# A change to a kernel

A Trainium2 kernel in Tile. Each change is traced through the code before it is run; then its result is given, and at the end why.

## The inputs

From the reference program:

~~~python
D_MODEL = 2048
BATCH = 1
SEQ = 256
DEPTH = 1
DEC_BATCH = 1
DEC_SEQ = 64
PAST_LEN = 256
CHUNK = 64
D_POOL = D_MODEL // 2
POOL_WINDOWS = (2, 4, 8, 16)
N_POOL_GROUPS = len(POOL_WINDOWS)
POOL_GC = D_POOL // N_POOL_GROUPS
POOL_HIST = max(POOL_WINDOWS) - 1
HEAD_DIM = 64
N_HEADS = (D_MODEL - D_POOL) // HEAD_DIM
N_KV_HEADS = 4
GROUP = N_HEADS // N_KV_HEADS
WINDOW = 128
WIN_CHUNKS = WINDOW // CHUNK
D_Q = N_HEADS * HEAD_DIM
D_KV = N_KV_HEADS * HEAD_DIM
D_IN = D_POOL + D_Q + 2 * D_KV
D_FF = ((8 * D_MODEL + 3 * 256 - 1) // (3 * 256)) * 256
EPS = 1e-6
NEG = -1e30
kernel_name = "hymba_pool_swa_sink_stream_step"
_drawn_inputs = setup_inputs
def setup_inputs(seed: int = 0) -> dict:
    key = jax.random.key(seed)
    ks = jax.random.split(key, 20)
    n = jax.random.normal
    f32 = jnp.float32
    def gain(k):
        return 1.0 + 0.02 * n(k, (DEPTH, D_MODEL), f32)
    return {
        "x_prompt": n(ks[0], (BATCH, SEQ, D_MODEL), f32),
        "x_sample": n(ks[1], (DEC_BATCH, DEC_SEQ, D_MODEL), f32),
        "cache_k": n(ks[2], (DEPTH, DEC_BATCH, WINDOW, N_KV_HEADS, HEAD_DIM), f32),
        "cache_v": n(ks[3], (DEPTH, DEC_BATCH, WINDOW, N_KV_HEADS, HEAD_DIM), f32),
        "state_pool": n(ks[4], (DEPTH, DEC_BATCH, POOL_HIST, D_POOL), f32),
        "g_mix_pre": gain(ks[5]),
        "w_in": n(ks[6], (DEPTH, D_MODEL, D_IN), f32) * D_MODEL ** -0.5,
        "pool_w": n(ks[7], (DEPTH, N_POOL_GROUPS, POOL_GC, POOL_GC), f32) * POOL_GC ** -0.5,
        "pool_scale": 1.0 + 0.02 * n(ks[8], (DEPTH, D_POOL), f32),
        "attn_sinks": 0.5 * n(ks[9], (DEPTH, N_HEADS), f32),
        "w_out": n(ks[10], (DEPTH, D_MODEL, D_MODEL), f32) * D_MODEL ** -0.5,
        "g_mix_post": gain(ks[11]),
        "g_ffn_pre": gain(ks[12]),
        "w_gate": n(ks[13], (DEPTH, D_MODEL, D_FF), f32) * D_MODEL ** -0.5,
        "w_up": n(ks[14], (DEPTH, D_MODEL, D_FF), f32) * D_MODEL ** -0.5,
        "w_down": n(ks[15], (DEPTH, D_FF, D_MODEL), f32) * D_FF ** -0.5,
        "g_ffn_post": gain(ks[16]),
    }
def setup_inputs(seed=0):
    import zlib
    import numpy as np
    out = dict(_drawn_inputs(seed))
    spreads = {}
    factors = {'g_mix_pre': 2.74,
     'pool_scale': 3.675,
     'attn_sinks': 64.0,
     'g_mix_post': 3.53,
     'g_ffn_pre': 3.482,
     'g_ffn_post': 18.075}
    for name, (base, spread) in spreads.items():
        noise = np.random.default_rng([zlib.crc32(name.encode()), seed]).standard_normal(out[name].shape)
        drawn = base * np.exp(spread * noise) if base else spread * noise
        out[name] = __import__('jax').numpy.asarray(drawn.astype(out[name].dtype))
    for name, factor in factors.items():
        out[name] = (out[name] * factor).astype(out[name].dtype)
    return out
~~~

## The kernel

This version passes the check below.

~~~python
import itertools
from contextlib import ExitStack
import numpy as np
import concourse.bass as bass
import concourse.tile as tile
from concourse import mybir
from concourse.masks import make_identity
from concourse._compat import with_exitstack
F32 = mybir.dt.float32
F32R = mybir.dt.float32r
AF = mybir.ActivationFunctionType
ALU = mybir.AluOpType
AX = mybir.AxisListType
TAIL = ((0, 1, "v"), (1, 2, "g"), (3, 1, "g"), (4, 2, "p"), (6, 2, "p"), (8, 2, "v"), (10, 1, "p"), (11, 1, "p"), (12, 2, "g"), (14, 2, "v"))
LNEXP = "natural_log_exp_and_others"
P = 128
D = 2048
KT = D // P
NPR = 256
NSA = 64
T = NPR + NSA
CH = 64
HIST = 15
UW = HIST + NPR + HIST + NSA
USA = HIST + NPR + HIST
FF = 5632
NFF = FF // P
NH = NFF // 2
EPS = 1e-6
AHEAD = 2
LEAD = 2
WINS = (2, 4, 8, 16)
C_PRE, C_POST, C_FPRE, C_FPOST, C_PSC, C_SINK, C_CNT = 0, 16, 32, 48, 64, 72, 80
NPAR = C_CNT + 64
@with_exitstack
def trunk_kernel(ctx, tc, xT, wkv, wi, wo, wgu, wg, wu, wd, pw, par, ckT, cv, spT, yT, okT, ovT, ocv, ou):
    nc = tc.nc
    top = ctx.enter_context(tc.tile_pool(name="top", bufs=1))
    wp = ctx.enter_context(tc.tile_pool(name="wp", bufs=3))
    big = ctx.enter_context(tc.tile_pool(name="big", bufs=1))
    ps = ctx.enter_context(tc.tile_pool(name="ps", bufs=4, space=bass.MemoryType.PSUM))
    tmp = ctx.enter_context(tc.tile_pool(name="tmp", bufs=2))
    def bank(tag, name):
        return ps.tile([P, 512], F32, tag=tag, name=name)
    def split(raw, n, name, eng):
        hi = wp.tile([P, 1024], F32R, tag="whi", name=f"hi_{name}")
        (eng.copy if eng is nc.scalar else eng.tensor_copy)(hi[:, :n], raw[:, :n])
        lo = wp.tile([P, 1024], F32R, tag="wlo", name=f"lo_{name}")
        nc.vector.tensor_tensor(lo[:, :n], raw[:, :n], hi.bitcast(F32)[:, :n], op=ALU.subtract)
        return hi, lo
    raws, turn = [(wp, "wraw", 3)], itertools.count()
    def chunk(src, kc, name, eng=nc.scalar):
        w = src.shape[2]
        n = kc * w
        pool, tag, bufs = raws[next(turn) % len(raws)]
        raw = pool.tile([P, 1024], F32, tag=tag, name=f"raw_{name}", bufs=bufs)
        nc.sync.dma_start(raw[:, :n].rearrange("p (k w) -> p k w", k=kc), src)
        hi, lo = split(raw, n, name, eng)
        return (hi[:, :n].rearrange("p (k w) -> p k w", k=kc),
                lo[:, :n].rearrange("p (k w) -> p k w", k=kc))
    def mm3(out, wh, wl, xh, xl, start, stop):
        nc.tensor.matmul(out, wh, xh, start=start, stop=False)
        nc.tensor.matmul(out, wh, xl, start=False, stop=False)
        nc.tensor.matmul(out, wl, xh, start=False, stop=stop)
    nc.scalar.preload_act_table_set(LNEXP)
    pr = top.tile([P, NPAR], F32, name="pr")
    nc.scalar.dma_start(pr, par)
    ident = top.tile([P, P], F32, name="ident")
    make_identity(nc, ident)
    ones = top.tile([P, P], F32, name="ones")
    nc.vector.memset(ones, 1.0)
    eps = top.tile([P, 1], F32, name="eps")
    nc.vector.memset(eps, EPS)
    def keep_warm(n, name):
        w = bank("a", f"warm_{name}")
        for _ in range(n):
            nc.tensor.matmul(w[:, :P], ones, ones, start=True, stop=True)
    def col(base, i):
        return pr[:, base + i : base + i + 1]
    def rstd(parts, name):
        ss = bank("a", f"ss_{name}")
        for i, q in enumerate(parts):
            nc.tensor.matmul(ss[:, :T], ones, q, start=(i == 0), stop=(i == len(parts) - 1))
        ln = tmp320(f"ln_{name}", "sq")
        nc.scalar.activation(ln, ss[:, :T], AF.Ln, bias=eps, scale=1.0 / D)
        v = tmp320(f"v_{name}")
        nc.vector.tensor_scalar(v, ss[:, :T], 1.0 / D, EPS, op0=ALU.mult, op1=ALU.add)
        y0 = ln
        nc.scalar.activation(y0, ln, AF.Exp, scale=-0.5)
        nc.vector.scalar_tensor_tensor(v, v, -0.5, y0, op0=ALU.mult, op1=ALU.mult)
        nc.vector.tensor_tensor(v, v, y0, op=ALU.mult)
        r = top.tile([P, T], F32, name=f"r_{name}", tag="r")
        nc.vector.scalar_tensor_tensor(r, v, 1.5, y0, op0=ALU.add, op1=ALU.mult)
        return r
    def scaled_split(hi, lo, src, g):
        nc.scalar.activation(hi, src, AF.Copy, scale=g)
        nc.vector.scalar_tensor_tensor(lo, src, g, hi.bitcast(F32), op0=ALU.mult, op1=ALU.subtract)
    def tmp320(name, tag="ev", bufs=3):
        return tmp.tile([P, T], F32, tag=tag, name=name, bufs=bufs)
    x = big.tile([P, KT, T], F32, tag="C", name="x")
    h1 = [big.tile([P, 2, 4, T], F32R, tag=f"A{i}", name=f"h1_{i}") for i in range(4)]
    def h1s(k):
        return h1[k // 4][:, 0, k % 4, :], h1[k // 4][:, 1, k % 4, :]
    keep_warm(9, "0")
    kv = [bank("g", f"kv_{m}") for m in range(4)]
    for k0, n in ((0, 1), (1, 1)) + tuple((k, 2) for k in range(2, KT, 2)):
        nc.sync.dma_start(x[:, k0 : k0 + n, :], xT[:, k0 : k0 + n, :])
        for k in range(k0, k0 + n):
            nc.scalar.activation(h1s(k)[0], x[:, k, :], AF.Copy, scale=col(C_PRE, k))
        wh, wl = chunk(wkv[:, k0 : k0 + n, :], n, f"kv{k0}", eng=nc.vector if k0 == 0 else nc.scalar)
        for k in range(k0, k0 + n):
            hh, hl = h1s(k)
            nc.vector.scalar_tensor_tensor(hl, x[:, k, :], col(C_PRE, k), hh.bitcast(F32),
                                           op0=ALU.mult, op1=ALU.subtract)
            for i, (ws, xs) in enumerate(((wh, hh), (wh, hl), (wl, hh))):
                for m in range(4):
                    nc.tensor.matmul(kv[m][:, :T], ws[:, k - k0, m * P : (m + 1) * P], xs,
                                     start=k == 0 and i == 0, stop=k == KT - 1 and i == 2)
    acc = top.tile([P, T], F32, name="acc0", tag="acc")
    for k in range(KT):
        if k == 0:
            nc.gpsimd.tensor_tensor(acc, x[:, 0, :], x[:, 0, :], op=ALU.mult)
        else:
            sq = tmp320(f"sqx{k}", "sq")
            nc.gpsimd.tensor_tensor(sq, x[:, k, :], x[:, k, :], op=ALU.mult)
            nc.gpsimd.tensor_tensor(acc, acc, sq, op=ALU.add)
    actx = ExitStack()
    at = actx.enter_context(tc.tile_pool(name="at", bufs=1))
    def gemm(specs, xs, evac, tag="g", kt=KT, ck=8, between=(), accs=None, first=True, last=True):
        accs = accs or [bank(tag[i % len(tag)], f"acc_{s[1]}") for i, s in enumerate(specs)]
        for c0 in range(0, kt, ck):
            n = min(ck, kt - c0)
            parts = [chunk(src(c0, n), n, f"{nm}_{c0}") for src, nm in specs]
            for step in between[c0 // ck : c0 // ck + 1]:
                for fn in step:
                    fn()
            for i, (wh, wl) in enumerate(parts):
                for k in range(n):
                    xh, xl = xs(c0 + k)
                    mm3(accs[i][:, :T], wh[:, k, :], wl[:, k, :], xh, xl,
                        first and c0 + k == 0, last and c0 + k == kt - 1)
        for i in range(len(specs)):
            evac(i, accs[i])
    q = big.tile([P, 2, 5, 8, CH], F32R, tag="C", name="q")
    def win(m):
        return lambda c, n: wi[m, :, c : c + n, :]
    def q_evac(i):
        def evac(_, acc):
            z = tmp320(f"z_{i}")
            nc.vector.tensor_tensor(z, acc[:, :T], r0, op=ALU.mult)
            zc = z.rearrange("p (c n) -> p c n", n=CH)
            nc.scalar.copy(q[:, 0, :, i, :], zc)
            nc.vector.tensor_tensor(q[:, 1, :, i, :], zc, q.bitcast(F32)[:, 0, :, i, :], op=ALU.subtract)
        return evac
    def q_tile(i, tag="g", between=()):
        gemm([(win(i), f"q{i}")], h1s, q_evac(i), tag=tag, between=between)
    first_q = {}
    def q_first(i):
        gemm([(win(i), f"q{i}")], h1s, lambda _, acc: first_q.update({i: acc}), tag="a")
    q_first(0)
    r0 = rstd([acc], "0")
    q_first(1)
    kT = at.tile([P, 2, 2, 512], F32R, name="kT")
    kraw = at.tile([P, 2, P], F32, name="kraw", tag="win", bufs=2)
    nc.sync.dma_start(kraw, ckT)
    cvr = at.tile([P, 2, 2, CH], F32, name="cvr", tag="win", bufs=2)
    nc.sync.dma_start(cvr, cv)
    nc.vector.memset(kT.bitcast(F32)[:, :, :, 448:512], 0.0)
    nc.scalar.copy(kT[:, 0, :, 320:448], kraw)
    nc.vector.tensor_tensor(kT[:, 1, :, 320:448], kraw, kT.bitcast(F32)[:, 0, :, 320:448], op=ALU.subtract)
    nc.scalar.dma_start(okT[:, :, 128:192], kraw[:, :, 64:128])
    nc.scalar.dma_start(ocv, cvr[:, 1])
    nsink = at.tile([P, 8], F32, name="nsink")
    nc.vector.tensor_scalar(nsink, pr[:, C_SINK : C_SINK + 8], -1.0, None, op0=ALU.mult)
    kvf = at.tile([P, 4, T], F32, name="kvf", tag="dd")
    kf, vf = kvf[:, 0:2, :], kvf[:, 2:4, :]
    for a in range(2):
        nc.vector.tensor_tensor(kf[:, a, :], kv[a][:, :T], r0, op=ALU.mult)
        nc.scalar.copy(kT[:, 0, a, :T], kf[:, a, :])
        nc.vector.tensor_tensor(kT[:, 1, a, :T], kf[:, a, :], kT.bitcast(F32)[:, 0, a, :T], op=ALU.subtract)
    for a in range(2):
        nc.vector.tensor_tensor(vf[:, a, :], kv[2 + a][:, :T], r0, op=ALU.mult)
    nc.scalar.dma_start(okT[:, :, 0:128], kf[:, :, 128:256])
    nc.scalar.dma_start(okT[:, :, 192:256], kf[:, :, 256:320])
    nc.scalar.dma_start(ovT, vf[:, :, 128:320])
    halves = (slice(0, CH), slice(CH, P))
    vb = big.tile([P, 7, 2, 2, P], F32R, tag="X", name="vb")
    for e in range(2):
        nc.gpsimd.memset(vb.bitcast(F32)[halves[e], :, :, :, halves[1 - e]], 0.0)
        for c in range(2):
            nc.scalar.copy(vb[halves[e], 5 + c, 0, :, halves[e]], cvr[halves[e], c])
            nc.vector.tensor_tensor(vb[halves[e], 5 + c, 1, :, halves[e]], cvr[halves[e], c],
                                    vb.bitcast(F32)[halves[e], 5 + c, 0, :, halves[e]], op=ALU.subtract)
    flat = kvf.rearrange("p m t -> p (m t)")
    for w in range(-1, 5):
        n = P if w < 4 else CH
        vt = bank("a", f"vt_{w}")
        for a in range(2):
            t0 = (2 + a) * T + CH * w
            nc.tensor.transpose(vt[:n, a * P : (a + 1) * P], flat[:, t0 : t0 + n], ident)
        vv = vt[:, : 2 * P].rearrange("p (a f) -> p a f", a=2)
        for e in range(2):
            if 0 <= w + e <= 4:
                src = vv[halves[e], :, halves[e]]
                nc.scalar.copy(vb[halves[e], w + e, 0, :, halves[e]], src)
                nc.vector.tensor_tensor(vb[halves[e], w + e, 1, :, halves[e]], src,
                                        vb.bitcast(F32)[halves[e], w + e, 0, :, halves[e]], op=ALU.subtract)
    for i in range(2):
        q_evac(i)(0, first_q[i])
    u = {}
    def u_group(g):
        ug = at.tile([P, 2, UW], F32, tag="u", name=f"u_{g}", bufs=2)
        u[g] = ug
        nc.gpsimd.memset(ug[:, :, 0:HIST], 0.0)
        nc.sync.dma_start(ug[:, :, HIST + NPR : USA], spT[:, 2 * g : 2 * g + 2, :])
    def u_tile(i, between=()):
        ug = u[i // 2][:, i % 2, :]
        def evac(_, acc):
            nc.vector.tensor_tensor(ug[:, HIST : HIST + NPR], acc[:, :NPR], r0[:, :NPR], op=ALU.mult)
            nc.vector.tensor_tensor(ug[:, USA:UW], acc[:, NPR:T], r0[:, NPR:T], op=ALU.mult)
        gemm([(win(8 + i), f"u{i}")], h1s, evac, between=between)
    M = [big.tile([P, 2, 4, T], F32R, tag=f"B{i}", name=f"M_{i}") for i in range(4)]
    chunks = (
        (0, 0, 0, (0,)),
        (64, 0, 0, (0, 1)),
        (128, 0, 0, (0, 1, 2)),
        (192, 0, 64, (1, 2, 3)),
        (256, 256, 0, (4, 5, 6)),
    )
    def attend_s(c, a):
        q0, w0, v0, blocks = chunks[c]
        nb = len(blocks)
        vs = slice(v0, v0 + CH * nb)
        nm = f"{c}_{a}"
        S = []
        for e in range(2):
            s = bank("a", f"S_{nm}_{e}")
            S.append(s.rearrange("p (j n) -> p j n", j=2))
            rows = slice(64 * e, 64 * e + 64)
            for j in range(2):
                i0 = 4 * a + 2 * j
                lh, ll = (q[rows, hl, c, i0 : i0 + 2, :].rearrange("p i n -> p (i n)") for hl in range(2))
                kh, kl = (kT[rows, hl, a, w0 : w0 + 256] for hl in range(2))
                o = s[:, 256 * j : 256 * j + 256]
                nc.tensor.matmul(o, lh, kh, start=True, stop=False)
                nc.tensor.matmul(o, lh, kl, start=False, stop=False)
                nc.tensor.matmul(o, ll, kh, start=False, stop=True)
        st = at.tile([P, 5, 4], F32, tag="st", name=f"st_{nm}", bufs=2)
        mx, ng, den, sk = st[:, 0], st[:, 1], st[:, 2], st[:, 3]
        ns = nsink[:, 4 * a : 4 * a + 4]
        pt = at.tile([P, 2, 3, 2, CH], F32, tag="P", name=f"P_{nm}", bufs=2)
        for e in range(2):
            nc.vector.reduce_max(mx[:, 2 * e : 2 * e + 2], S[e][:, :, vs], axis=AX.X)
        nc.vector.scalar_tensor_tensor(ng, mx, -0.125, ns, op0=ALU.mult, op1=ALU.min)
        nc.vector.tensor_tensor(sk, ng, ns, op=ALU.subtract)
        for e in range(2):
            for j in range(2):
                g = 2 * e + j
                nc.scalar.activation(pt[:, j, :nb, e, :], S[e][:, j, vs].rearrange("p (n k) -> p n k", k=CH),
                                     AF.Exp, bias=ng[:, g : g + 1], scale=0.125, accum_out=den[:, g : g + 1])
        nc.scalar.activation(sk, sk, AF.Exp)
        nc.vector.tensor_tensor(den, den, sk, op=ALU.add)
        nc.vector.reciprocal(den, den)
        for e in range(2):
            for j in range(2):
                g = 2 * e + j
                nc.vector.tensor_scalar(pt[:, j, :nb, e, :], pt[:, j, :nb, e, :], den[:, g : g + 1], None,
                                        op0=ALU.mult)
        return pt
    def attend_t(c, a, pt):
        nb = len(chunks[c][3])
        tp = at.tile([P, 2, 3, 256], F32R, tag="PT", name=f"PT_{c}_{a}")
        flat_p = pt.rearrange("p j n e k -> p j n (e k)")
        for b0 in range(0, nb, 2):
            m = min(2, nb - b0)
            tb = bank("a", f"T_{c}_{a}_{b0}")
            for b in range(m):
                for j in range(2):
                    o = 256 * b + P * j
                    nc.tensor.transpose(tb[:, o : o + P], flat_p[:, j, b0 + b, :], ident)
            src = tb[:, : 256 * m].rearrange("p (b n) -> p b n", b=m)
            nc.scalar.copy(tp[:, 0, b0 : b0 + m, :], src)
            nc.vector.tensor_tensor(tp[:, 1, b0 : b0 + m, :], src, tp.bitcast(F32)[:, 0, b0 : b0 + m, :],
                                    op=ALU.subtract)
        return tp
    def attend_o(c, a, tp):
        q0, _, _, blocks = chunks[c]
        O = bank("a", f"O_{c}_{a}")
        for b, t in enumerate(blocks):
            vh, vl = (vb[:, t, hl, a, :] for hl in range(2))
            nc.tensor.matmul(O[:, :256], vh, tp[:, 0, b, :], start=(b == 0), stop=False)
            nc.tensor.matmul(O[:, :256], vh, tp[:, 1, b, :], start=False, stop=False)
            nc.tensor.matmul(O[:, :256], vl, tp[:, 0, b, :], start=False, stop=(b == len(blocks) - 1))
        mh, ml = (M[2 + a][:, hl, :, q0 : q0 + CH] for hl in range(2))
        ov = O[:, :256].rearrange("p (i n) -> p i n", i=4)
        nc.scalar.copy(mh, ov)
        nc.vector.tensor_tensor(ml, ov, mh.bitcast(F32), op=ALU.subtract)
    sums = {}
    def pool_win(i):
        g = i // 2
        w = WINS[g]
        s, lo = u[g][:, i % 2, :], 0
        for step in (1, 2, 4, 8):
            if step >= w:
                break
            last = 2 * step == w
            s2 = at.tile([P, UW], F32, tag="sum" if last else "win", name=f"win_{i}_{step}", bufs=2)
            lo += step
            nc.gpsimd.tensor_tensor(s2[:, lo:], s[:, lo:], s[:, lo - step : UW - step], op=ALU.add)
            s = s2
        sums[i] = s
    def pool_prep(g):
        ug = u[g]
        gs = slice(2 * g, 2 * g + 2)
        nc.scalar.dma_start(ou[:, gs, 0:HIST], ug[:, :, NPR : NPR + HIST])
        nc.scalar.dma_start(ou[:, gs, HIST:], ug[:, :, UW - HIST : UW])
        wh, wl = chunk(pw[g], 2, f"pw{g}")
        cnt = pr[:, C_CNT + 16 * g : C_CNT + 16 * g + 16]
        dd = at.tile([P, 2, 2, T], F32R, tag="dd", name=f"dd_{g}")
        for k in range(2):
            s, uk = sums[2 * g + k], ug[:, k, :]
            a, b = HIST + 16, HIST + NPR
            nc.vector.tensor_tensor(s[:, HIST:a], s[:, HIST:a], cnt, op=ALU.mult)
            nc.vector.tensor_tensor(s[:, HIST:a], s[:, HIST:a], uk[:, HIST:a], op=ALU.subtract)
            for r in (slice(a, b), slice(USA, UW)):
                nc.vector.scalar_tensor_tensor(s[:, r], s[:, r], 1.0 / WINS[g], uk[:, r],
                                               op0=ALU.mult, op1=ALU.subtract)
            for r, o in ((slice(HIST, b), slice(0, NPR)), (slice(USA, UW), slice(NPR, T))):
                nc.scalar.copy(dd[:, 0, k, o], s[:, r])
                nc.vector.tensor_tensor(dd[:, 1, k, o], s[:, r], dd.bitcast(F32)[:, 0, k, o], op=ALU.subtract)
        return g, wh, wl, dd
    def pool_mm(g, wh, wl, dd):
        for o in range(2):
            acc = bank("a", f"po_{g}_{o}")
            for k in range(2):
                sl = slice(o * P, o * P + P)
                mm3(acc[:, :T], wh[:, k, sl], wl[:, k, sl], dd[:, 0, k, :], dd[:, 1, k, :], k == 0, k == 1)
            i = 2 * g + o
            mh, ml = M[i // 4][:, 0, i % 4, :], M[i // 4][:, 1, i % 4, :]
            nc.scalar.activation(mh, acc[:, :T], AF.Copy, scale=col(C_PSC, i))
            nc.vector.scalar_tensor_tensor(ml, acc[:, :T], col(C_PSC, i), mh.bitcast(F32),
                                           op0=ALU.mult, op1=ALU.subtract)
    state = {}
    def st_s(c, a):
        return lambda: state.update({(c, a): attend_s(c, a)})
    def st_t(c, a):
        return lambda: state.update({(c, a): attend_t(c, a, state[c, a])})
    def st_o(c, a):
        return lambda: attend_o(c, a, state[c, a])
    def st_prep(g):
        return lambda: state.update({g: pool_prep(g)})
    def st_mm(g):
        return lambda: pool_mm(*state[g])
    def unit(n):
        cur = [(c, a) for a in range(2) for c in range(5)]
        first = [st_t(*cur[n - 1])] if 0 < n <= len(cur) else []
        first += [st_s(*cur[n])] if n < len(cur) else []
        return [first, [st_o(*cur[n - 1])] if 0 < n <= len(cur) else []]
    for i in range(2, 5):
        q_tile(i)
    for i in range(3):
        q_tile(5 + i, between=unit(i))
    n = 3
    for g in (3, 2, 1, 0):
        u_group(g)
        for i in (2 * g + 1, 2 * g):
            steps = unit(n)
            if i % 2 == 0 and g < 3:
                steps[0] = steps[0] + [st_prep(g + 1)]
            elif g < 2:
                steps[0] = [st_mm(g + 2)] + steps[0]
            u_tile(i, between=steps)
            pool_win(i)
            n += 1
    st_prep(0)()
    def Ms(k):
        m = M[(2, 1, 3, 0)[k // 4]]
        return m[:, 0, k % 4, :], m[:, 1, k % 4, :]
    x2 = big.tile([P, KT, T], F32, tag="X", name="x2")
    for c in range(4):
        nc.sync.dma_start(x2[:, 4 * c : 4 * c + 4, :], xT[:, 4 * c : 4 * c + 4, :])
    mix = big.tile([P, KT, T], F32, tag="C", name="mix")
    acc1 = top.tile([P, T], F32, name="acc1", tag="acc")
    last_sq = []
    def wout(m):
        return lambda c, n: wo[m, :, c : c + n, :]
    def sq_acc(m, src, acc, nm):
        if m == 0:
            nc.scalar.activation(acc, src, AF.Square)
        else:
            s = tmp320(f"sq_{nm}_{m}", "sq")
            nc.scalar.activation(s, src, AF.Square)
            if m == KT - 1:
                last_sq.append(s)
            else:
                nc.gpsimd.tensor_tensor(acc, acc, s, op=ALU.add)
    for m0 in range(0, KT, 2):
        between = ([st_mm(1)], [st_mm(0)]) if m0 == 0 else ()
        def evac(i, a, m0=m0):
            m = m0 + i
            sq_acc(m, a[:, :T], acc1, "mix")
            nc.scalar.activation(mix[:, m, :], a[:, :T], AF.Copy, scale=col(C_POST, m))
        gemm([(wout(m), f"o{m}") for m in (m0, m0 + 1)], Ms, evac, between=between)
        if m0 == 0:
            actx.close()
            fctx = ctx.enter_context(tc.tile_pool(name="ff", bufs=1))
            raws += [(fctx, "wraw2", 3)]
        if m0 == 2:
            pf = fctx.tile([P, 2, 2, AHEAD, T], F32R, tag="A4", name="pf")
            for i, src in enumerate((x2, mix)):
                for k in range(AHEAD):
                    scaled_split(pf[:, i, 0, k, :], pf[:, i, 1, k, :], src[:, k, :], col(C_FPRE, k))
    ahead = chunk(wgu[:, 0:AHEAD, :], AHEAD, "gu0")
    r1 = rstd([acc1, last_sq.pop()], "1")
    h2 = [big.tile([P, 2, 4, T], F32R, tag=f"B{i}", name=f"h2_{i}") for i in range(4)]
    gu = [bank("ga"[m // 2], f"gu_{m}") for m in range(4)]
    qd = [bank("agga"[m], f"qd_{m}") for m in range(4)]
    wh, wl = ahead
    for i, accs in enumerate((gu, qd)):
        for m in range(4):
            sl = slice(m * P, m * P + P)
            for k in range(AHEAD):
                mm3(accs[m][:, :T], wh[:, k, sl], wl[:, k, sl], pf[:, i, 0, k, :], pf[:, i, 1, k, :],
                    k == 0, i == 1 and k == AHEAD - 1)
    qr = fctx.tile([P, 4, T], F32, tag="A5", name="qr")
    order = (*range(AHEAD, KT), *range(AHEAD))
    def residual(n):
        k = order[n]
        t = tmp320(f"t_{k}")
        nc.vector.tensor_tensor(t, mix[:, k, :], r1, op=ALU.mult)
        eng = nc.vector if n < 2 or k % 2 == 0 else nc.gpsimd
        return eng.tensor_tensor(x2[:, k, :], x2[:, k, :], t, op=ALU.add)
    for n in range(LEAD):
        residual(n)
    for n, k in enumerate(order):
        if n + LEAD < KT:
            added = residual(n + LEAD)
        if k >= AHEAD and k % 2 == 0:
            wh, wl = chunk(wgu[:, k : k + 2, :], 2, f"gu{k}")
        hh, hl = h2[k // 4][:, 0, k % 4, :], h2[k // 4][:, 1, k % 4, :]
        scaled_split(hh, hl, x2[:, k, :], col(C_FPRE, k))
        nc.scalar.activation(mix[:, k, :], x2[:, k, :], AF.Square)
        if n >= KT - 4:
            m = n - KT + 4
            nc.vector.tensor_tensor(qr[:, m, :], qd[m][:, :T], r1, op=ALU.mult)
        if k >= AHEAD:
            for m in range(4):
                sl = slice(m * P, m * P + P)
                mm3(gu[m][:, :T], wh[:, k % 2, sl], wl[:, k % 2, sl], hh, hl, False, k == KT - 1)
    with tc.issue_after(added.ins):
        for k in range(1, KT):
            nc.gpsimd.tensor_tensor(mix[:, 0, :], mix[:, 0, :], mix[:, k, :], op=ALU.add)
    def h2s(k):
        return h2[k // 4][:, 0, k % 4, :], h2[k // 4][:, 1, k % 4, :]
    def wgs(n):
        return lambda c, l: wg[n, :, c : c + l, :]
    def wus(n):
        return lambda c, l: wu[n, :, c : c + l, :]
    acc3 = top.tile([P, T], F32, name="acc3", tag="acc")
    r2 = last_sig = None
    for half in range(2):
        s = [big.tile([P, 2, 4, T], F32R, tag=f"A{i}", name=f"s{half}_{i}") for i in range(4)]
        s += [fctx.tile([P, 2, 4, T], F32R, tag="A4", name=f"s{half}_4"),
              fctx.tile([P, 2, 2, T], F32R, tag="A5", name=f"s{half}_5")]
        def ss(k):
            return s[k // 4][:, 0, k % 4, :], s[k // 4][:, 1, k % 4, :]
        def evac_gu(n, ag, au, extra=None):
            nm = f"{half}_{n}"
            g = tmp320(f"g_{nm}", "ev")
            uu = fctx.tile([P, T], F32, tag="ev2", name=f"u_{nm}", bufs=2)
            for i, (o, acc) in enumerate(((g, ag), (uu, au))):
                src = acc[:, :T]
                if extra is not None:
                    nc.vector.tensor_tensor(o, src, extra[:, i, :], op=ALU.add)
                    src = o
                nc.vector.tensor_tensor(o, src, r2, op=ALU.mult)
            sg = fctx.tile([P, T], F32, tag="sg", name=f"sg_{nm}", bufs=2)
            nonlocal last_sig
            last_sig = nc.scalar.activation(sg, g, AF.Sigmoid)
            nc.gpsimd.tensor_tensor(g, g, uu, op=ALU.mult)
            nc.vector.tensor_tensor(g, g, sg, op=ALU.mult)
            sh, sl = ss(n)
            nc.scalar.copy(sh, g)
            nc.vector.tensor_tensor(sl, g, sh.bitcast(F32), op=ALU.subtract)
        def gate_up(b):
            held = []
            gemm([(wgs(b), f"g{b}"), (wus(b), f"u{b}")], h2s, lambda i, a: held.append(a), tag="ga")
            return held
        n0 = 0
        if half == 0:
            held = gate_up(0)
            r2 = rstd([mix[:, 0, :]], "2")
            evac_gu(0, gu[0], gu[1], qr[:, 0:2, :])
            evac_gu(1, gu[2], gu[3], qr[:, 2:4, :])
            evac_gu(2, *held)
            n0 = 3
            f = big.tile([P, KT, T], F32, tag="C", name="f")
        for n in range(n0, NH):
            evac_gu(n, *gate_up(half * NH + n - 2))
        if half:
            with tc.issue_after(last_sig.ins):
                nc.scalar.preload_act_table_set(LNEXP)
        for m in range(KT):
            def evac(_, a, m=m):
                if m == KT - 1:
                    if half:
                        sq_acc(m, a[:, :T], acc3, "f")
                        nc.scalar.activation(f[:, m, :], a[:, :T], AF.Copy, scale=col(C_FPOST, m))
                elif half == 0:
                    nc.scalar.copy(f[:, m, :], a[:, :T])
                else:
                    nc.vector.tensor_tensor(f[:, m, :], f[:, m, :], a[:, :T], op=ALU.add)
                    sq_acc(m, f[:, m, :], acc3, "f")
                    nc.scalar.activation(f[:, m, :], f[:, m, :], AF.Copy, scale=col(C_FPOST, m))
            if m == KT - 1 and half == 0:
                held = bank("g", "acc_last")
            gemm([((lambda c, l, m=m: wd[half, m, :, c : c + l, :]), f"d{half}_{m}")], ss, evac, kt=NH,
                 tag="ag"[m % 2], accs=[held] if m == KT - 1 else None,
                 first=half == 0 or m < KT - 1, last=half == 1 or m < KT - 1)
    r3 = rstd([acc3, last_sq.pop()], "3")
    plan = TAIL
    pre = {}
    for k, n, how in plan:
        for j in range(k, k + n):
            if how == "p":
                pre[j] = bank("ga"[len(pre) % 2], f"y_{j}")
                nc.tensor.matmul(pre[j][:, :T], ident, x2[:, j, :], start=True, stop=False)
    keep_warm(6, "3")
    for k, n, how in plan:
        fk = f[:, k : k + n, :]
        rb = r3[:, None, :].to_broadcast([P, n, T])
        nc.vector.tensor_tensor(fk, fk, rb, op=ALU.mult)
        if how == "p":
            for j in range(k, k + n):
                nc.tensor.matmul(pre[j][:, :T], ident, f[:, j, :], start=False, stop=True)
                nc.scalar.copy(f[:, j, :], pre[j][:, :T])
        else:
            eng = nc.gpsimd if how == "g" else nc.vector
            eng.tensor_tensor(fk, fk, x2[:, k : k + n, :], op=ALU.add)
        nc.sync.dma_start(yT[:, k : k + n, :], fk)
_OUTS = {"yT": (P, KT, T), "okT": (P, 2, 256), "ovT": (P, 2, 192), "ocv": (P, 2, 64), "ou": (P, 8, 2 * HIST)}
def _head_order():
    order = []
    for a in range(2):
        for i in range(4):
            for h in (4 * (2 * a) + i, 4 * (2 * a + 1) + i):
                order.extend(range(64 * h, 64 * h + 64))
    return np.array(order)
def kernel(x_prompt, x_sample, cache_k, cache_v, state_pool, g_mix_pre, w_in, pool_w, pool_scale,
           attn_sinks, w_out, g_mix_post, g_ffn_pre, w_gate, w_up, w_down, g_ffn_post):
    import concourse.bacc as _bacc
    from concourse.bass_utils import run_bass_kernel_spmd as _run
    A = np.asarray
    def tiles(w):
        K, N = w.shape
        return w.reshape(K // P, P, N // P, P).transpose(2, 1, 0, 3)
    def vec(g, n):
        return A(g).reshape(n, P).T
    heads = _head_order()
    xt = np.concatenate([A(x_prompt)[0], A(x_sample)[0]], axis=0).T.reshape(KT, P, T).transpose(1, 0, 2)
    win = A(w_in)[0]
    u_c, q_c, k_c, v_c = np.split(win, [1024, 2048, 2304], axis=1)
    wkv = np.concatenate([k_c, v_c], axis=1).reshape(KT, P, 512).transpose(1, 0, 2)
    wqu = tiles(np.concatenate([q_c[:, heads], u_c], axis=1))
    w_o = A(w_out)[0]
    pool_rows, attn_rows = w_o[:1024], w_o[1024:][heads]
    wot = tiles(np.concatenate([attn_rows[:512], pool_rows[512:], attn_rows[512:], pool_rows[:512]], axis=0))
    wdt = A(w_down)[0].reshape(2, NH, P, KT, P).transpose(0, 3, 2, 1, 4)
    wgt, wut = tiles(A(w_gate)[0]), tiles(A(w_up)[0])
    wgu = np.stack([wgt[0], wut[0], wgt[1], wut[1]]).transpose(1, 2, 0, 3).reshape(P, KT, 512)
    sinks = A(attn_sinks)[0].reshape(4, 2, 2)
    sk = np.concatenate([np.repeat(sinks[:, :, i].reshape(1, 8), 64, axis=0) for i in range(2)], axis=0)
    cnt = np.array([[1.0 / min(t + 1, w) for t in range(16)] for w in WINS], np.float32).reshape(1, 64)
    par = np.concatenate([vec(g_mix_pre, 16), vec(g_mix_post, 16), vec(g_ffn_pre, 16), vec(g_ffn_post, 16),
                          vec(pool_scale, 8), sk, np.repeat(cnt, P, axis=0)], axis=1)
    cvt = A(cache_v)[0, 0].reshape(2, 64, 2, 2, 64).transpose(3, 1, 0, 2, 4).reshape(P, 2, 2, 64)
    ins = {
        "xT": xt, "wkv": wkv, "wi": wqu, "wo": wot, "wgu": wgu, "wg": wgt[2:], "wu": wut[2:],
        "wd": wdt, "pw": A(pool_w)[0].reshape(4, 2, P, 256).transpose(0, 2, 1, 3), "par": par,
        "ckT": A(cache_k)[0, 0].reshape(P, 2, P).transpose(2, 1, 0), "cv": cvt,
        "spT": A(state_pool)[0, 0].reshape(HIST, 8, P).transpose(2, 1, 0),
    }
    nc = _bacc.Bacc("TRN2", target_bir_lowering=False, num_devices=1)
    arrays, args = {}, []
    for name, a in ins.items():
        a = np.ascontiguousarray(a)
        arrays[name] = a
        args.append(nc.dram_tensor(name, a.shape, F32, kind="ExternalInput").ap())
    for name, shape in _OUTS.items():
        args.append(nc.dram_tensor(name, shape, F32, kind="ExternalOutput").ap())
    with tile.TileContext(nc) as tc:
        trunk_kernel(tc, *args)
    r = _run(nc, [arrays], core_ids=[0]).results[0]
    y = r["yT"].transpose(2, 1, 0).reshape(T, D)
    kk = r["okT"].transpose(2, 1, 0).reshape(256, 4, 64)
    vv = r["ovT"].transpose(2, 1, 0).reshape(192, 4, 64)
    vc = r["ocv"].reshape(2, 64, 2, 64).transpose(1, 2, 0, 3).reshape(64, 4, 64)
    uu = r["ou"].transpose(2, 1, 0).reshape(2, HIST, 1024)
    return (y[None, :NPR], y[None, NPR:], kk[None, None, :128], vv[None, None, :128], uu[None, :1],
            kk[None, None, 128:], np.concatenate([vc, vv[128:]], axis=0)[None, None], uu[None, 1:])
~~~

## The check

Each version is built for the chip and then run in the instruction-level simulator with its race detector on. The run must end, and the outputs must be finite and agree with the reference within bounds. A version can fail by a data race, a semaphore race, a deadlock, NaN or inf, wrong values, a read of memory that it has not written, or a refusal by the build. The simulator fills memory that was never written with NaN and refuses most reads of bytes that still belong to an earlier tile. Tile gives a tile its slot at its first write; tiles of one tag take their slots in the order in which the code first writes them, while other ready work may be reordered; a deadlock over slots is found when the kernel is built.

## Change 1, to the kernel above

~~~diff
--- before.py
+++ after.py
@@ -141,16 +141,25 @@
                         first and c0 + k == 0, last and c0 + k == kt - 1)
         for i in range(len(specs)):
             evac(i, accs[i])
+    halves = (slice(0, CH), slice(CH, P))
     q = big.tile([P, 2, 5, 8, CH], F32R, tag="C", name="q")
     def win(m):
         return lambda c, n: wi[m, :, c : c + n, :]
+    def chunked(z):
+        return z.rearrange("p (c n) -> p c n", n=CH)
     def q_evac(i):
         def evac(_, acc):
             z = tmp320(f"z_{i}")
             nc.vector.tensor_tensor(z, acc[:, :T], r0, op=ALU.mult)
-            zc = z.rearrange("p (c n) -> p c n", n=CH)
-            nc.scalar.copy(q[:, 0, :, i, :], zc)
-            nc.vector.tensor_tensor(q[:, 1, :, i, :], zc, q.bitcast(F32)[:, 0, :, i, :], op=ALU.subtract)
+            zs = at.tile([P, T], F32, tag="win", name=f"zs_{i}", bufs=2)
+            hs = at.tile([P, T], F32R, tag="sum", name=f"hs_{i}", bufs=2)
+            for e, rows in enumerate(halves):
+                nc.sync.dma_start(zs[halves[1 - e]], z[rows])
+                nc.scalar.copy(q[rows, e, :, i, :], chunked(z[rows]))
+            nc.scalar.copy(hs, zs)
+            for e, rows in enumerate(halves):
+                nc.vector.tensor_tensor(q[rows, 1 - e, :, i, :], chunked(zs[rows]), chunked(hs.bitcast(F32)[rows]),
+                                        op=ALU.subtract)
         return evac
     def q_tile(i, tag="g", between=()):
         gemm([(win(i), f"q{i}")], h1s, q_evac(i), tag=tag, between=between)
@@ -160,15 +169,22 @@
     q_first(0)
     r0 = rstd([acc], "0")
     q_first(1)
-    kT = at.tile([P, 2, 2, 512], F32R, name="kT")
-    kraw = at.tile([P, 2, P], F32, name="kraw", tag="win", bufs=2)
+    kh = at.tile([P, 2, 2, 512], F32R, name="kh")
+    kl = at.tile([P, 2, 512], F32R, name="kl")
+    nc.vector.memset(kh.bitcast(F32)[:, :, :, 448:512], 0.0)
+    nc.vector.memset(kl.bitcast(F32)[:, :, 448:512], 0.0)
+    def put_k(c0, own, other):
+        c = slice(c0, c0 + own.shape[2])
+        for e, rows in enumerate(halves):
+            nc.scalar.copy(kh[rows, e, :, c], own[rows])
+            nc.vector.tensor_tensor(kl[rows, :, c], own[rows], kh.bitcast(F32)[rows, e, :, c], op=ALU.subtract)
+            nc.scalar.copy(kh[rows, 1 - e, :, c], other[rows])
+    kraw = at.tile([P, 2, 2, P], F32, name="kraw", tag="P", bufs=2)
     nc.sync.dma_start(kraw, ckT)
     cvr = at.tile([P, 2, 2, CH], F32, name="cvr", tag="win", bufs=2)
     nc.sync.dma_start(cvr, cv)
-    nc.vector.memset(kT.bitcast(F32)[:, :, :, 448:512], 0.0)
-    nc.scalar.copy(kT[:, 0, :, 320:448], kraw)
-    nc.vector.tensor_tensor(kT[:, 1, :, 320:448], kraw, kT.bitcast(F32)[:, 0, :, 320:448], op=ALU.subtract)
-    nc.scalar.dma_start(okT[:, :, 128:192], kraw[:, :, 64:128])
+    put_k(T, kraw[:, 0], kraw[:, 1])
+    nc.scalar.dma_start(okT[:, :, 128:192], kraw[:, 0, :, 64:128])
     nc.scalar.dma_start(ocv, cvr[:, 1])
     nsink = at.tile([P, 8], F32, name="nsink")
     nc.vector.tensor_scalar(nsink, pr[:, C_SINK : C_SINK + 8], -1.0, None, op0=ALU.mult)
@@ -176,14 +192,15 @@
     kf, vf = kvf[:, 0:2, :], kvf[:, 2:4, :]
     for a in range(2):
         nc.vector.tensor_tensor(kf[:, a, :], kv[a][:, :T], r0, op=ALU.mult)
-        nc.scalar.copy(kT[:, 0, a, :T], kf[:, a, :])
-        nc.vector.tensor_tensor(kT[:, 1, a, :T], kf[:, a, :], kT.bitcast(F32)[:, 0, a, :T], op=ALU.subtract)
+    ks = at.tile([P, 2, T], F32, name="ks", tag="PT")
+    for e, rows in enumerate(halves):
+        nc.sync.dma_start(ks[halves[1 - e]], kf[rows])
+    put_k(0, kf, ks)
     for a in range(2):
         nc.vector.tensor_tensor(vf[:, a, :], kv[2 + a][:, :T], r0, op=ALU.mult)
     nc.scalar.dma_start(okT[:, :, 0:128], kf[:, :, 128:256])
     nc.scalar.dma_start(okT[:, :, 192:256], kf[:, :, 256:320])
     nc.scalar.dma_start(ovT, vf[:, :, 128:320])
-    halves = (slice(0, CH), slice(CH, P))
     vb = big.tile([P, 7, 2, 2, P], F32R, tag="X", name="vb")
     for e in range(2):
         nc.gpsimd.memset(vb.bitcast(F32)[halves[e], :, :, :, halves[1 - e]], 0.0)
@@ -236,15 +253,14 @@
         for e in range(2):
             s = bank("a", f"S_{nm}_{e}")
             S.append(s.rearrange("p (j n) -> p j n", j=2))
-            rows = slice(64 * e, 64 * e + 64)
+            rows = halves[e]
+            keys = slice(w0, w0 + 256)
             for j in range(2):
                 i0 = 4 * a + 2 * j
-                lh, ll = (q[rows, hl, c, i0 : i0 + 2, :].rearrange("p i n -> p (i n)") for hl in range(2))
-                kh, kl = (kT[rows, hl, a, w0 : w0 + 256] for hl in range(2))
+                qs = q[:, e, c, i0 : i0 + 2, :].rearrange("p i n -> p (i n)")
                 o = s[:, 256 * j : 256 * j + 256]
-                nc.tensor.matmul(o, lh, kh, start=True, stop=False)
-                nc.tensor.matmul(o, lh, kl, start=False, stop=False)
-                nc.tensor.matmul(o, ll, kh, start=False, stop=True)
+                nc.tensor.matmul(o, qs, kh[:, e, a, keys], start=True, stop=False)
+                nc.tensor.matmul(o, qs[rows], kl[rows, a, keys], start=False, stop=True)
         st = at.tile([P, 5, 4], F32, tag="st", name=f"st_{nm}", bufs=2)
         mx, ng, den, sk = st[:, 0], st[:, 1], st[:, 2], st[:, 3]
         ns = nsink[:, 4 * a : 4 * a + 4]
@@ -331,7 +347,7 @@
         return g, wh, wl, dd
     def pool_mm(g, wh, wl, dd):
         for o in range(2):
-            acc = bank("a", f"po_{g}_{o}")
+            acc = bank("g", f"po_{g}_{o}")
             for k in range(2):
                 sl = slice(o * P, o * P + P)
                 mm3(acc[:, :T], wh[:, k, sl], wl[:, k, sl], dd[:, 0, k, :], dd[:, 1, k, :], k == 0, k == 1)
@@ -353,9 +369,8 @@
         return lambda: pool_mm(*state[g])
     def unit(n):
         cur = [(c, a) for a in range(2) for c in range(5)]
-        first = [st_t(*cur[n - 1])] if 0 < n <= len(cur) else []
-        first += [st_s(*cur[n])] if n < len(cur) else []
-        return [first, [st_o(*cur[n - 1])] if 0 < n <= len(cur) else []]
+        got = lambda st, m: [st(*cur[m])] if 0 <= m < len(cur) else []
+        return [got(st_s, n) + got(st_o, n - 2), got(st_t, n - 1)]
     for i in range(2, 5):
         q_tile(i)
     for i in range(3):
@@ -573,11 +588,13 @@
     cnt = np.array([[1.0 / min(t + 1, w) for t in range(16)] for w in WINS], np.float32).reshape(1, 64)
     par = np.concatenate([vec(g_mix_pre, 16), vec(g_mix_post, 16), vec(g_ffn_pre, 16), vec(g_ffn_post, 16),
                           vec(pool_scale, 8), sk, np.repeat(cnt, P, axis=0)], axis=1)
+    ck4 = A(cache_k)[0, 0].reshape(P, 2, 2, 64).transpose(2, 3, 1, 0)
+    ckt = np.stack([ck4, ck4[::-1]], axis=2).reshape(P, 2, 2, P)
     cvt = A(cache_v)[0, 0].reshape(2, 64, 2, 2, 64).transpose(3, 1, 0, 2, 4).reshape(P, 2, 2, 64)
     ins = {
         "xT": xt, "wkv": wkv, "wi": wqu, "wo": wot, "wgu": wgu, "wg": wgt[2:], "wu": wut[2:],
         "wd": wdt, "pw": A(pool_w)[0].reshape(4, 2, P, 256).transpose(0, 2, 1, 3), "par": par,
-        "ckT": A(cache_k)[0, 0].reshape(P, 2, P).transpose(2, 1, 0), "cv": cvt,
+        "ckT": ckt, "cv": cvt,
         "spT": A(state_pool)[0, 0].reshape(HIST, 8, P).transpose(2, 1, 0),
     }
     nc = _bacc.Bacc("TRN2", target_bir_lowering=False, num_devices=1)
~~~

### Trace

1. Hunks in order.
 - q_evac: `halves` moves up, `chunked` is new, and tiles `zs` (at, tag "win") and `hs` (at, tag "sum") are added. The second axis of `q` changes from hi/lo to head half e.
 - K side: `kT` becomes `kh` [P,2,2,512] and `kl` [P,2,512]. `put_k` is new. `kraw` becomes [P,2,2,P] in tag "P". `ks` sits in tag "PT".
 - attend_s: three K=64 matmuls become one K=128 and one K=64.
 - pool_mm: its bank moves from PSUM tag "a" to "g".
 - unit: st_o moves to n-2 in the first step, and st_t to the second step.
 - Host: `ckT` gains an own/swapped axis.

2. q_evac, does each half hold the right thing? For e=0 the DMA puts z[0:64] into zs[64:128], and e=1 puts z[64:128] into zs[0:64]. `q[rows, e]` gets the hi of its own rows. `q[rows, 1 - e]` gets zs-hs on those rows, which is the lo part of the other half. So q[:,0] has hi of half 0 in rows 0-63 and its lo in rows 64-127; q[:,1] mirrors it. `hs` and the hi in `q` come from the same ScalarE copy of equal values. Both VectorE inputs start at the same partition, 0 or 64, so they share a quadrant. DMA source and target are both F32, so the sync queue does no cast.

3. K side. `kraw[:, 0]` is [P,2,128], so c is 320:448; `kf` has shape[2]=320, so c is 0:320. `kh[rows, e]` gets own, and `kh[rows, 1 - e]` gets the swapped half. Thus kh[:,e] carries K of half e in both row halves. `kl[rows]` is own minus hi. Columns 448:512 of both are cleared by the two memsets. Chunk 4 reads 256:512 and chunk 0 reads 0:256, so every column has a writer.

4. Host array. ck4 is (e,d,a,t), and its flattened form equals the old [128,2,128] layout. `ck4[::-1]` swaps e. Stacked on axis 2 it gives [P,own/other,a,t], as `put_k(T, kraw[:, 0], kraw[:, 1])` expects. The okT store takes index 0. This agrees.

5. Scores. The K=128 product gives qh·kh + ql·kh, and `qs[rows]` with `kl[rows]` adds qh·kl: the same three terms as before. Do two row tiles now collide in one bank? The Trainium skill's PSUM page warns of different row tiles of one tiling mode writing one bank and quadrant at once. Here the full-array matmul occupies every row group, including the 64 rows of the following one, so the two share array rows. The measured case in the page is not this mix, and the page does not settle mixed modes; a small doubt remains.

6. SBUF space, since kl adds 4096 bytes per partition.
 - top: 576+512+512+32+1280+1280 = 4192.
 - wp: 9×4096 = 36864.
 - big: 20480+40960+40960+20480 = 122880.
 - tmp: 6×1280 = 7680.
 - at: kh 8192, kl 4096, win 2816, P 6144, PT 6144, nsink 32, dd 5120, u 5632, st 192, sum 2816 = 41184.
 The sum is 212800 against about 208 KiB. It fits by a thin margin; allocations made outside the printed lines are not visible.

7. Slots. In "win", cvr comes first, then zs_0, zs_1 and on, then the pool windows. cvr is released by the vb copies and the ocv store, which wait on no later "win" tile. "P" holds kraw and then the pt tiles; "PT" (one slot) holds ks, then tp. With the new unit, tp(n-1) is written in the second step of unit n and read by st_o in the first step of unit n+1, before tp(n) is written. pt(n-2) is consumed in unit n-1, before pt(n). No cycle arises.

8. PSUM tag "g". In the first wout gemm, step 0 runs st_mm(1) with two po banks, then acc_o0 and acc_o1 are written, then st_mm(0) takes two more. Two held plus two gives four slots, which matches bufs=4. This holds.

9. unit, run by hand. `cur` has 10 entries, indices 0 to 9, the last being (4,1).
 - unit(0): S(0).
 - unit(1): S(1); T(0).
 - unit(2): S(2), O(0); T(1).
 - unit(5): S(5), O(3); T(4). Index 5 is (0,1), and q_tile(7) precedes it.
 Calls are made for i=0,1,2 in the q loop and then from `n = 3` across eight u tiles, so n = 3..10. unit(9) gives S(9), O(7), T(8). unit(10) gives O(8) and T(9). `got(st_o, n - 2)` yields O(9) only at n=11.

10. Does anything call O(9) elsewhere? After the loop come `st_prep(0)()` and the wout gemm with `between = ([st_mm(1)], [st_mm(0)])`, both unchanged. No `unit(11)` and no `st_o(4, 1)` appears. The old unit(10) ran T(9) and O(9) together; the new one leaves `PT_4_1` without a reader.

11. What does O(9) write? attend_o(4,1) has q0=256 and `M[2 + a]` = M[3], so it writes `M[3][:, hl, :, 256:320]`, both hi and lo, for all four i. O(5)..O(8) write columns 0:256 of M[3]. pool_mm writes only M[0] and M[1]. So columns 256:320 have no writer at all. M_3 is the first tile of tag B3, so nothing has filled those bytes before.

12. Who reads them? `Ms(k)` for k=8..11 maps to M[3] and passes `m[:, 0, k % 4, :]`, all 320 columns, into the wout matmuls in their c0=8 step. The sixteen output tiles all read the unwritten columns. Every sample token in mix and yT would depend on them.

13. Weighing. The layout, host, slot and bank changes close. The thin space margin and the mixed row tiles are only possibilities. The missing O(4,1) is certain on every schedule, since the instruction is never emitted. The forecast is a read of never-written memory in M[3], columns 256:320, by the first wout gemm.

Verdict before the run: it reads memory that it has not written, or goes out of bounds (chance of passing: 3 in 100).

### Result

The version read memory that it had not written, or went out of bounds.

~~~text
RuntimeError: Attempt to read data for sbuf tensor M_3_681 (id: 91) accessed memory that's partially uninitialized
~~~

## Trying a fix

Step 10 found it. M_3 in the message is the tile `M[3]`, and the unwritten part is columns 256:320, which only `attend_o(4, 1)` writes. That call must come before `x2`, which takes over the "X" slot of the `vb` it reads.

~~~diff
--- before.py
+++ after.py
@@ -388,4 +388,5 @@
             pool_win(i)
             n += 1
+    st_o(4, 1)()
     st_prep(0)()
     def Ms(k):
~~~

PT_4_1 is written in unit(10), so the added call has its input and fills hi and lo of columns 256:320 for all four i. It takes one bank of PSUM tag "a" and no new SBUF, and runs while `vb` and `at` are live. The run already passed the build and reached the output projection. What remains is a race or a value error that the first fault hid. Chance of passing: 91 in 100.

The patched version passed the check.

The run confirms that the missing call was the fault, and that space and mixed row tiles pass the check; a chip was not tried. The added call cures it. "must come before `x2`" is false: `x2`'s first write waits for the last use of `vb`, even one coded later, and `attend_o` needs nothing of `x2`. By the code, the first between step of the first `wout` gemm would do too.

## Why change 1 failed

The rule that decides is the check's: no read of memory that the version has not written. By the code, a chip would multiply leftover SBUF bytes into the 64 sample tokens of `yT`, so it would be harmed too (not run).

Before the change, `unit(10)` ran the transpose step and the output step of index 9 together, so the calls could stop at n = 10.

The trace in hindsight. Steps 9 and 10 decided it: running `unit` by hand to n = 10 and finding no later call. Steps 11 and 12 located the unwritten columns and their reader. The recounts agree: 41184 bytes in `at`, 212800 in all, just below the limit of about 208 KiB.

The patched version keeps the same tiles, so the thin space sum of step 6 is settled: the build accepts it. It also keeps the mixed K=128 and K=64 matmuls of step 5. The simulator accepts them. Whether a chip does stays open, since the collision that the Trainium skill's PSUM page reports was measured between row tiles of one tiling mode.

To carry over. When a change delays one stage of a hand-written software pipeline by one more trip, list the last trips with real indices and confirm that every stage still runs for the last item before its output is read.
